# A change to a kernel

A Trainium2 kernel in raw Bass. Each change is traced through the code before it is run; then its result is given, and at the end why.

## The inputs

From the reference program:

~~~python
D_MODEL = 1024
BATCH = 1
SEQ = 256
DEPTH = 2
CHUNK = 64
Q_BLOCK = 128
ROPE_THETA = 500000.0
NORM_EPS = 1e-6
NEG_INF = -1e30
N_EVEN = (DEPTH + 1) // 2
N_ODD = DEPTH // 2
H_A = 8
Q_LORA = 256
KV_LORA = 128
NOPE_A = 64
ROPE_A = 32
V_A = 64
H_B = 8
DH_B = 64
ROT_B = DH_B // 4
H_IDX = 8
D_IDX = 32
ROT_IDX = D_IDX // 4
TOPK_MAX = 256
EVEN_SPLIT_SIZES = (Q_LORA, KV_LORA, ROPE_A, H_B * DH_B, H_B * DH_B, H_B * DH_B, H_IDX * D_IDX, D_IDX, H_IDX)
IN_EVEN = sum(EVEN_SPLIT_SIZES)
MIX_EVEN = H_A * V_A + H_B * DH_B
H_C = 8
DH_C = 64
ROT_C = DH_C // 4
IN_ODD = 3 * H_C * 2 * DH_C
MIX_ODD = H_C * 2 * DH_C
D_FF = 2816
N_EXP = 8
TOP_E = 2
D_FF_E = 3584
kernel_name = 'hybrid_mla_dsa_diffattn_moe_streaming'
_drawn_inputs = setup_inputs
def setup_inputs(seed: int = 0) -> dict:
    key = jax.random.key(seed)
    keys = jax.random.split(key, 32)
    kl = [keys[i] for i in range(32)]
    f32 = jnp.float32
    def w(i, shape, fan_in):
        return jax.random.normal(kl[i], shape, f32) * fan_in ** -0.5
    def gain(i, shape):
        return 1.0 + 0.02 * jax.random.normal(kl[i], shape, f32)
    E, O = N_EVEN, N_ODD
    return {
        'x': jax.random.normal(kl[0], (BATCH, SEQ, D_MODEL), f32),
        'ev_norm_mix': gain(1, (E, D_MODEL)),
        'ev_w_in': w(2, (E, D_MODEL, IN_EVEN), D_MODEL),
        'ev_g_q_lat': gain(3, (E, Q_LORA)),
        'ev_w_uq': w(4, (E, Q_LORA, H_A * (NOPE_A + ROPE_A)), Q_LORA),
        'ev_g_kv_lat': gain(5, (E, KV_LORA)),
        'ev_w_ukv': w(6, (E, KV_LORA, H_A * (NOPE_A + V_A)), KV_LORA),
        'ev_g_idx_k': gain(7, (E, D_IDX)),
        'ev_w_out': w(8, (E, MIX_EVEN, D_MODEL), MIX_EVEN),
        'ev_norm_ffn': gain(9, (E, D_MODEL)),
        'ev_w_gate': w(10, (E, D_MODEL, D_FF), D_MODEL),
        'ev_w_up': w(11, (E, D_MODEL, D_FF), D_MODEL),
        'ev_w_down': w(12, (E, D_FF, D_MODEL), D_FF),
        'od_norm_mix': gain(13, (O, D_MODEL)),
        'od_w_qkv': w(14, (O, D_MODEL, IN_ODD), D_MODEL),
        'od_lambda_q1': 0.1 * jax.random.normal(kl[15], (O, DH_C), f32),
        'od_lambda_k1': 0.1 * jax.random.normal(kl[16], (O, DH_C), f32),
        'od_lambda_q2': 0.1 * jax.random.normal(kl[17], (O, DH_C), f32),
        'od_lambda_k2': 0.1 * jax.random.normal(kl[18], (O, DH_C), f32),
        'od_g_sub': gain(19, (O, 2 * DH_C)),
        'od_w_out': w(20, (O, MIX_ODD, D_MODEL), MIX_ODD),
        'od_norm_ffn': gain(21, (O, D_MODEL)),
        'od_w_router': w(22, (O, D_MODEL, N_EXP), D_MODEL),
        'od_w_gate_e': w(23, (O, N_EXP, D_MODEL, D_FF_E), D_MODEL),
        'od_w_up_e': w(24, (O, N_EXP, D_MODEL, D_FF_E), D_MODEL),
        'od_w_down_e': w(25, (O, N_EXP, D_FF_E, D_MODEL), D_FF_E),
        'final_norm': gain(26, (D_MODEL,)),
    }
def setup_inputs(seed=0):
    import zlib
    import numpy as np
    out = dict(_drawn_inputs(seed))
    spreads = {}
    factors = {'ev_g_q_lat': 3.838,
     'od_norm_mix': 2.691,
     'final_norm': 22.131,
     'od_lambda_k1': 3.233,
     'od_lambda_k2': 5.143,
     'od_g_sub': 3.308,
     'od_norm_ffn': 3.071}
    for name, (base, spread) in spreads.items():
        noise = np.random.default_rng([zlib.crc32(name.encode()), seed]).standard_normal(out[name].shape)
        drawn = base * np.exp(spread * noise) if base else spread * noise
        out[name] = __import__('jax').numpy.asarray(drawn.astype(out[name].dtype))
    for name, factor in factors.items():
        out[name] = (out[name] * factor).astype(out[name].dtype)
    return out
~~~

## The kernel

This version passes the check below. Parts that the changes do not touch are left out, as marked.

~~~python
import math
from contextlib import ExitStack
import concourse.bass as bass
from concourse import mybir
ALU = mybir.AluOpType
ACT = mybir.ActivationFunctionType
AX = mybir.AxisListType
F32 = mybir.dt.float32
F32R = mybir.dt.float32r
I32 = mybir.dt.int32
U32 = mybir.dt.uint32
P = 128
S, D = 256, 1024
T = S // P
KC = D // P
EPS = 1e-6
# ... lines 17 to 19 left out
H = 8
NOPE, ROPE_A, V_A = 64, 32, 64
# ... lines 22 to 24 left out
D_FF, D_FF_E, N_EXP = 2816, 3584, 8
# ... lines 26 to 32 left out
RAW, HL = 7, 3
TW = 2048
# ... lines 35 to 40 left out
T_MOE = T_OUT1 + 4
AHEAD = 3
# ... lines 43 to 55 stand in the diff
def ffn_tiles(n):
# ... lines 57 to 66 left out
def job_tiles(n):
    if n == 0:
        return [0, 1], [2, 3], []
    b = 4 + 6 * (n - 1)
    if n < E_STEPS:
        return [b, b + 1], [b + 2, b + 3], [b + 4, b + 5]
    return [], [], [b, b + 1]
def trunk(nc, a):
    x_in, consts_in, rope_in, out = a["x"], a["consts"], a["rope"], a["out"]
    with ExitStack() as ctx:
        base = 16512
        limit = 229368
        def at(name, offset, shape, dt=F32):
            return nc.alloc_sbuf_tensor_at(name, shape, dt, offset=offset).ap()
        top = [base]
        def sb(name, shape, dt=F32):
            size = 4
            for n in shape[1:]:
                size *= n
            o = top[0]
            top[0] = (o + size + 31) // 32 * 32
            assert top[0] <= limit, (name, top[0])
            return at(name, o, shape, dt), o
        def sem(name):
            return ctx.enter_context(nc.semaphore(name))
        raw, _ = sb("raw", [P, RAW, TW])
        w_hi, _ = sb("w_hi", [P, HL, TW], F32R)
        w_lo, _ = sb("w_lo", [P, HL, TW], F32R)
        x, _ = sb("x_sb", [P, T, D])
        xt_hi, xt_at = sb("xt_hi", [P, KC, S], F32R)
        xt_lo, _ = sb("xt_lo", [P, KC, S], F32R)
        z, z_at = sb("z", [P, T, ZW])
        qa, qa_at = sb("qa", [P, T, H, NOPE + ROPE_A])
        ka, ka_at = sb("ka", [P, T, H, NOPE + ROPE_A])
        qk_t, qk_at = sb("qk_t", [P, 2, KC, S])
# ... lines 102 to 104 left out
        pt, _ = sb("pt", [P, 2, 2, P])
        cst, _ = sb("cst", [P, N_CONST])
        rope, _ = sb("rope_sb", [P, T, N_ROT])
        key_mask, _ = sb("key_mask", [P, T, S])
        gains, _ = sb("gains", [P, N_GAINS])
        stat, _ = sb("stat", [P, 96])
        sums, _ = sb("sums", [P, 64])
        peak, _ = sb("peak", [P, 4, 2])
# ... lines 113 to 120 stand in the diff
        lat_hi = at("lat_hi", qk_at, [P, 3, S], F32R)
        lat_lo = at("lat_lo", qk_at + 3072, [P, 3, S], F32R)
        qb_t = at("qb_t", xt_at + 4096, [P, 4, S])
        kb_t = at("kb_t", xt_at + 12288, [P, 4, S])
        ob_hi = at("ob_hi", qk_at, [P, 4, S], F32R)
# ... lines 126 to 138 left out
        xg_tok = at("xg_tok", xt_at + 8192, [P, D])
        zeros = at("zeros", qa_at, [P, D])
        gain_row = at("gain_row", idx_at, [P, D])
        y_hi = at("y_hi", qa_at, [P, D], F32R)
        y_lo = at("y_lo", qa_at + 4096, [P, D], F32R)
# ... lines 144 to 153 stand in the diff
        wr = at("wr", pr_at + 4096, [P, KC, N_EXP])
        wr_hi = at("wr_hi", pr_at + 4352, [P, KC, N_EXP], F32R)
        wr_lo = at("wr_lo", pr_at + 4608, [P, KC, N_EXP], F32R)
        final_gain = at("final_gain", pr_at, [P, D])
# ... lines 158 to 160 left out
        junk = at("junk", sc_at + 2048, [P, D])
        ident = cst[:, K_ID:K_ID + P]
        iota = cst[:, K_IOTA:K_IOTA + P]
        tri = cst[:, K_TRI:K_TRI + P]
        iota_e = cst[:, K_E:K_E + 8]
        ones, _ = sb("ones", [P, P])
        ones_r, _ = sb("ones_r", [P, P], F32R)
        tri_r, _ = sb("tri_r", [P, P], F32R)
        iota_1, _ = sb("iota_1", [P, P])
        chose_r, _ = sb("chose_r", [P, T, 8], F32R)
        hidden = [cst[:, K_HID:K_HID + P], cst[:, K_HID + P:K_HID + P + S]]
        B = [nc.alloc_psum_tensor(f"bank{i}", [P, 512], F32).ap() for i in range(8)]
# ... lines 173 to 179 left out
        tile_used = sem("tile_used")
# ... lines 181 to 183 left out
        squares = sem("squares")
        var_ready = sem("var_ready")
        root_ready = sem("root_ready")
# ... lines 187 to 190 left out
        inv_ready = sem("inv_ready")
# ... lines 192 to 194 left out
        o_t = sem("o_t")
        o_filled_hi = sem("o_filled_hi")
# ... lines 197 to 240 left out
        hi_gathered = sem("hi_gathered")
# ... lines 242 to 248 stand in the diff
        m_t = sem("m_t")
        m_thi = sem("m_thi")
        m_tlo = sem("m_tlo")
        sel_ready = sem("sel_ready")
# ... lines 253 to 255 left out
        sel_turned = sem("sel_turned")
        sel_t_ready = sem("sel_t_ready")
        y_hi_ready = sem("y_hi_ready")
        y_lo_ready = sem("y_lo_ready")
        scattered = sem("scattered")
        added = sem("added")
        late_landed = sem("late_landed")
        zeros_set = sem("zeros_set")
        rows_cleared = sem("rows_cleared")
        gain_row_landed = sem("gain_row_landed")
        rows_scaled = sem("rows_scaled")
# ... lines 267 to 273 stand in the diff
        w_in, w_out0, w_qkv, w_out1 = a["ev_w_in"][0], a["ev_w_out"][0], a["od_w_qkv"][0], a["od_w_out"][0]
# ... lines 275 to 318 left out
        def _(sp):
            sp.dma_start(x[:, :, :], x_in[0].rearrange("(b p) d -> p b d", p=P)).then_inc(x_landed, 16)
            for i, (chunks, width, src) in enumerate(PRE):
# ... lines 322 to 328 stand in the diff
                for n in range(E_STEPS + 1):
                    g, u, d = job_tiles(n)
                    srcs = [gate_w[:, 4 * k:4 * k + 4, 512 * n:512 * n + 512] for k in range(len(g))]
                    srcs += [up_w[:, 4 * k:4 * k + 4, 512 * n:512 * n + 512] for k in range(len(u))]
# ... lines 333 to 339 stand in the diff
                            s = (T_MOE + i) % RAW
                            sp.wait_ge(lo_ready, j * JOB + T_MOE + i - RAW + 1)
# ... lines 342 to 361 stand in the diff
        def _(act):
            act.dma_start(cst[:, :], consts_in).then_inc(cst_landed, 16)
            act.dma_start(gain_rows[G_MIX0:G_MIX0 + 8, :], a["ev_norm_mix"][0].rearrange("(c p) -> c p", p=P)).then_inc(mix_landed, 16)
            def hi_part(i, size=None):
                size = size_of[i] if size is None else size
                act.wait_ge(raw_landed[i % RAW], 16 * (i // RAW + 1))
                if i >= HL:
                    act.wait_ge(tile_used, i - HL + 1)
                act.activation(w_hi[:, i % HL, 0:size], raw[:, i % RAW, 0:size], ACT.Copy).then_inc(hi_ready, 1)
            def job_hi(j, i):
                g = T_MOE + i
                act.wait_ge(raw_landed[g % RAW], j * (16 * JOB // RAW) + 16 * (g // RAW + 1))
                act.wait_ge(tile_used, j * JOB + g - HL + 1)
                act.activation(w_hi[:, g % HL, :], raw[:, g % RAW, :], ACT.Copy).then_inc(hi_ready, 1)
            counts = {"squares": 0, "var": 0}
            def token_squares(col):
                for b in range(T):
                    if b:
                        act.wait_ge(squares, counts["squares"])
                    act.activation(junk, x[:, b], ACT.Square, scale=1.0 / 32, accum_out=stat[:, col + b:col + b + 1])\
                       .then_inc(squares, 1)
                    counts["squares"] += 1
            def root(c0, n):
                counts["var"] += 1
                act.wait_ge(var_ready, counts["var"])
                act.activation(stat[:, c0:c0 + n], stat[:, c0:c0 + n], ACT.Sqrt).then_inc(root_ready, 1)
# ... lines 388 to 675 left out
            for b in range(T):
                act.wait_ge(xn_split_lo, b + 1)
                act.activation(xn[:, b], xn[:, b], ACT.Copy, scale=stat[:, 6 + b:7 + b]).then_inc(rows_scaled, 1)
            act.wait_ge(chosen, 2)
            act.activation(moe_s[:, 32:34], moe_s[:, 32:34], ACT.Exp).then_inc(gate_exp, 1)
            def take_next(j):
                act.wait_ge(tile_used, j * JOB + T_MOE + job_tiles(E_STEPS - 1)[1][-1] + 1)
                for k in range(2):
# ... lines 684 to 694 stand in the diff
                        if i >= AHEAD:
                            job_hi(j, i)
                    if g:
                        act.wait_ge(tile_used, j * JOB + T_MOE + g[-1] + 1)
                        if n:
                            act.wait_ge(m_h, j * E_STEPS + n)
# ... lines 701 to 707 stand in the diff
                           .then_inc(m_thi, 1)
                    if n == E_STEPS:
                        job_hi(j, d[1])
# ... lines 711 to 729 stand in the diff
                    ("ev_norm_ffn", G_FFN0, 8), ("od_norm_mix", G_MIX1, 8), ("od_g_sub", G_SUB, 1),
# ... lines 731 to 734 left out
            pool.dma_start(g_idx, a["ev_g_idx_k"].to_broadcast([P, D_IDX])).then_inc(small_landed, 16)
            for k, name in enumerate(("od_lambda_q1", "od_lambda_k1", "od_lambda_q2", "od_lambda_k2")):
                pool.dma_start(lam_in[:, k], a[name].to_broadcast([P, DH])).then_inc(small_landed, 16)
            pool.memset(ones[:, :], 1.0).then_inc(ones_set, 1)
# ... lines 739 to 743 left out
            def rotate(qk, n):
# ... lines 745 to 755 left out
                pool.tensor_tensor(x1, x1, t2, ALU.subtract)
                pool.tensor_tensor(x2, x2, t1, ALU.add).then_inc(qk_roped, 1)
            rotate(z[:, :, Q_B:V_B].rearrange("p b (n d) -> p b n d", n=2 * H), 2 * H)
            pool.wait_ge(x_added, 1)
            pool.memset(zeros, 0.0).then_inc(zeros_set, 1)
# ... lines 761 to 766 stand in the diff
# ... lines 767 to 769 left out
            for n in range(2 * H):
# ... lines 771 to 773 left out
                pool.tensor_scalar(p_1, p_1, stat[:, COEF + n:COEF + n + 1], None, ALU.mult).then_inc(weighed, 1)
                pool.wait_ge(weighed, n + 1)
                pool.tensor_tensor(p_0, p_0, p_1, ALU.add).then_inc(mixed, 1)
# ... lines 777 to 782 left out
            pool.dma_start(final_gain[:, :], a["final_norm"].rearrange("(o d) -> o d", o=1).to_broadcast([P, D]))\
                .then_inc(late_landed, 16)
            pool.dma_start(gain_row, a["od_norm_ffn"].to_broadcast([P, D])).then_inc(gain_row_landed, 16)
            pool.wait_ge(rows_scaled, T)
            pool.wait_ge(rows_known, 1)
            pool.wait_ge(rows_cleared, 16 * COLS)
            for b in range(T):
# ... lines 790 to 795 stand in the diff
            def link(ins):
                steps[0] += 1
                ins.then_inc(v_step, 1)
                dve.wait_ge(v_step, steps[0])
            def lo_part(i):
                size = size_of[i]
                dve.wait_ge(hi_ready, i + 1)
                dve.tensor_tensor(w_lo[:, i % HL, 0:size], raw[:, i % RAW, 0:size], w_hi[:, i % HL, 0:size].bitcast(F32),
                                  ALU.subtract).then_inc(lo_ready, 1)
            def job_lo(j, i):
                g = T_MOE + i
                dve.wait_ge(hi_ready, j * JOB + g + 1)
                dve.tensor_tensor(w_lo[:, g % HL, :], raw[:, g % RAW, :], w_hi[:, g % HL, :].bitcast(F32), ALU.subtract)\
                   .then_inc(lo_ready, 1)
            counts = {"squares": 0, "root": 0, "chunks": 0, "inverse": 0}
            def inverse_root(c0, n, squared, scale=1.0):
                counts["squares"] += squared
                dve.wait_ge(squares, counts["squares"])
                dve.tensor_scalar(stat[:, c0:c0 + n], stat[:, c0:c0 + n], scale, EPS, ALU.mult, ALU.add).then_inc(var_ready, 1)
                counts["root"] += 1
                dve.wait_ge(root_ready, counts["root"])
                dve.reciprocal(stat[:, c0:c0 + n], stat[:, c0:c0 + n]).then_inc(inv_ready, 1)
                counts["inverse"] += 1
                dve.wait_ge(inv_ready, counts["inverse"])
# ... lines 820 to 1147 left out
            turn(18, 2, lambda g: turn_c(1, 0, g))
            head_norm(0, 2)
            turn(20, 2, lambda g: turn_c(1, 1, g))
            lo_part(T_OUT1)
            dve.wait_ge(rows_cleared, 16 * COLS)
            def beside_second(i):
                if i == 1:
                    qkv_unit(5)
                elif i == 2:
# ... lines 1157 to 1170 left out
            dve.tensor_scalar(iota_1, iota, 1.0, None, ALU.add).then_inc(iota_ready, 1)
            dve.wait_ge(wr_split, 4)
            dve.tensor_tensor(wr_lo[:, :, :], wr[:, :, :], wr_hi[:, :, :].bitcast(F32), ALU.subtract).then_inc(wr_split_lo, 1)
# ... lines 1174 to 1176 left out
            def gain_rows_of(b):
                dve.wait_ge(x_added, 6 + 2 * b)
                dve.tensor_tensor(xn[:, b], x[:, b], gain_row, ALU.mult).then_inc(rows_gained, 1)
            gain_rows_of(0)
            fill_block(0, lambda c: G_FFN1 + c)
# ... lines 1182 to 1193 stand in the diff
                    e = dve.tensor_tensor(xg_lo[:, 4 * k:4 * k + 4, :], B[1 + 2 * k].rearrange("p (c t) -> p c t", c=4),
                                          xg_hi[:, 4 * k:4 * k + 4, :].bitcast(F32), ALU.subtract)
                e.then_inc(xg_lo_ready, 1)
            def small(c, n=16):
                return moe_s[:, c:c + n]
# ... lines 1199 to 1208 stand in the diff
                link(dve.max(top[:, b], lg[:, b]))
                link(dve.max_index(top_i[:, b], top[:, b], lg[:, b]))
                link(dve.tensor_copy(pick[:, b], top_i[:, b, 0:2]))
                dve.tensor_scalar(pick_0[:, b], iota_e, pick[:, b, 0:1], None, ALU.is_equal)
                link(dve.tensor_scalar(tmp[:, b], iota_e, pick[:, b, 1:2], None, ALU.is_equal))
                dve.tensor_tensor(chose_r[:, b], pick_0[:, b], tmp[:, b], ALU.add).then_inc(chosen, 1)
# ... lines 1215 to 1220 left out
            chose = chose_r[:, :, :].bitcast(F32)
# ... lines 1222 to 1225 left out
            for b in range(T):
                one = dve.tensor_scalar(sel[:, b, :], iota_1, spot[:, b, 0:1], None, ALU.is_equal)
            one.then_inc(sel_ready, 1)
            for b in range(T):
                dve.wait_ge(xn_split, b + 1)
# ... lines 1231 to 1294 stand in the diff
                    if d:
                        dve.wait_ge(m_thi, j * E_STEPS + n)
# ... lines 1297 to 1342 stand in the diff
                pe.matmul(out_ap, l_hi, r_hi, start=first, stop=False)
                pe.matmul(out_ap, l_hi, r_lo, start=False, stop=False)
                return pe.matmul(out_ap, l_lo, r_hi, start=False, stop=last)
# ... lines 1346 to 1798 left out
            def gather_first(part, half):
# ... lines 1800 to 1803 left out
                m.then_inc(hi_gathered if part is xn_hi else gathered, 1)
            def turn_next(j):
                pe.wait_ge(x_rows_landed, j * 16 + 16)
                for half in range(2):
# ... lines 1808 to 1815 stand in the diff
            pe.wait_ge(sel_ready, 1)
# ... lines 1817 to 1819 left out
# ... lines 1820 to 1828 stand in the diff
                        pe.wait_ge(hi_ready, j * JOB + g + 1)
# ... lines 1830 to 1832 left out
                        pe.wait_ge(lo_ready, j * JOB + g + 1)
# ... lines 1834 to 1836 left out
                        m.then_inc(tile_used, 1)
                def turn_h(n):
# ... lines 1839 to 1846 stand in the diff
                pe.wait_ge(xg_lo_ready, j + 1)
                for n in range(E_STEPS + 1):
                    g, u, d = job_tiles(n)
                    if g:
# ... lines 1851 to 1858 stand in the diff
                        if n:
                            pe.wait_ge(m_h, j * E_STEPS + n)
# ... lines 1861 to 1866 stand in the diff
# ... lines 1867 to 1869 left out
                            pe.wait_ge(lo_ready, j * JOB + k + 1)
                            for c in range(4):
                                m = with_lo(B[5 + half][:, :], ht_hi[:, c, turned(n - 1)], lo_of(k, c, 512), n == E_STEPS and c == 3)
# ... lines 1873 to 1892 stand in the diff
# ... lines 1893 to 1919 left out
    return c, np.concatenate(r, axis=1).astype(np.float32)
# ... lines 1921 to 1936 left out
~~~

## The check

Each version is built for the chip and then run in the instruction-level simulator with its race detector on. The run must end, and the outputs must be finite and agree with the reference within bounds. A version can fail by a data race, a semaphore race, a deadlock, NaN or inf, wrong values, a read of memory that it has not written, or a refusal by the build. The simulator fills memory that was never written with NaN and refuses most reads of bytes that still belong to an earlier tile.

## Change 1, to the kernel above

~~~diff
--- before.py
+++ after.py
@@ -43,13 +43,15 @@
 E_STEPS = D_FF_E // 512
 JOB = 6 * E_STEPS
 MAX_OVER = 3
-COLS = N_EXP + MAX_OVER + 1
-SLOTS = COLS * P
+COLS = N_EXP + MAX_OVER
+SLOTS = (COLS + 1) * P
+EMPTY = COLS * P
+LAST = N_EXP - 1
 FILL_FFN, FILL_QKV, FILL_MOE = 8, 24, 40
 QKV_COLS = [0, 1024, 2048, 512, 1536, 2560]
 NEXT_X = 20
 assert JOB % RAW == 0 and JOB % HL == 0
-COEF, RECIP_1, HEAD_MS, LAM, NEG_LAM = 16, 32, 64, 80, 84
+COEF, RECIP_1, HEAD_MS, LAM, NEG_LAM, LAST_MS = 16, 32, 64, 80, 84, 88
 G_MIX0, G_QL, G_KV, G_FFN0, G_MIX1, G_SUB, G_FFN1, N_GAINS = 0, 8, 10, 11, 19, 27, 28, 36
 K_ID, K_IOTA, K_TRI, K_HID, K_E, N_CONST = 0, 128, 256, 384, 768, 776
 R_16, R_8, R_4, N_ROT = 0, 32, 48, 56
@@ -113,8 +115,9 @@
         recip, _ = sb("recip", [P, 8])
         top8, _ = sb("top8", [P, 8])
         over, _ = sb("over", [P, 5], I32)
-        rows, _ = sb("rows", [P, 2 * T], U32)
+        rows, _ = sb("rows", [P, 4 * T], U32)
         x_rows = nc.dram_tensor("x_rows", [SLOTS, D], F32, kind="Internal").ap()
+        y_rows = nc.dram_tensor("y_rows", [SLOTS, D], F32, kind="Internal").ap()
         xn = at("xn", z_at + 16384, [P, T, D])
         sg = at("sg", z_at, [P, T, 512])
         hh = at("hh", z_at + 4096, [P, T, 512])
@@ -144,10 +147,9 @@
         sel = at("sel", qa_at + 8192, [P, T, P], F32R)
         sel_t = at("sel_t", qa_at + 9216, [P, S], F32R)
         ident_r = at("ident_r", qa_at + 10240, [P, P], F32R)
-        place = at("place", qa_at + 10752, [P, T, COLS])
-        gate = at("gate", qa_at + 10752 + 96, [P, T, COLS])
-        place_now = at("place_now", qa_at + 10944, [P, T])
-        gate_now = at("gate_now", qa_at + 10976, [P, T])
+        y = at("y", qa_at, [P, D])
+        y_got = at("y_got", qk_at, [P, 2 * T, D])
+        gained = at("gained", xt_at + 8192, [P, 512])
         moe_s = at("moe_s", pr_at + 4928, [P, 240])
         top_i = at("top_i", pr_at + 4864, [P, T, 8], U32)
         over_s = at("over_s", sc_at + 1024, [P, 144])
@@ -242,7 +244,10 @@
         rows_gained = sem("rows_gained")
         gate_exp = sem("gate_exp")
         places = sem("places")
-        place_copied = sem("place_copied")
+        y_out = sem("y_out")
+        y_stored = sem("y_stored")
+        y_rows_known = sem("y_rows_known")
+        y_got_landed = sem("y_got_landed")
         routed = sem("routed")
         m_silu = sem("m_silu")
         m_h = sem("m_h")
@@ -267,7 +272,9 @@
         rows_known = sem("rows_known")
         rows_sent = sem("rows_sent")
         x_rows_landed = sem("x_rows_landed")
+        half_gained = sem("half_gained")
         done = sem("done")
+        done_1 = sem("done_1")
         stored = sem("stored")
         def col_tile(w, half, c0, width):
             return w.rearrange("(c p) f -> p c f", p=P)[:, 4 * half:4 * half + 4, c0:c0 + width]
@@ -322,7 +329,7 @@
                 if i >= RAW:
                     sp.wait_ge(lo_ready, i - RAW + 1)
                 sp.dma_start(slot(raw, i % RAW, chunks, width), src).then_inc(raw_landed[i % RAW], 16)
-            def load(j, e, wanted):
+            def load(j, e, wanted, last=False):
                 gate_w = a["od_w_gate_e"][0, bass.ds(e, 1)].rearrange("o (c p) f -> p (o c) f", p=P)
                 up_w = a["od_w_up_e"][0, bass.ds(e, 1)].rearrange("o (c p) f -> p (o c) f", p=P)
                 down_w = a["od_w_down_e"][0, bass.ds(e, 1)].rearrange("o (c p) f -> p (o c) f", p=P)
@@ -333,7 +340,7 @@
                     srcs += [down_w[:, 4 * n - 4:4 * n, 512 * k:512 * k + 512] for k in range(len(d))]
                     for i, src in zip(g + u + d, srcs):
                         if i in wanted:
-                            if i == NEXT_X:
+                            if i == NEXT_X and not last:
                                 sp.wait_ge(rows_sent, 16 * 2 * T)
                                 sp.wait_ge(gathered, j * 2 + 2)
                                 sp.dma_start(xg_tok, x_rows[bass.ds((j + 1) * P, P)]).then_inc(x_rows_landed, 16)
@@ -342,20 +349,20 @@
                             sp.dma_start(slot(raw, s, 4, 512), src).then_inc(raw_landed[s], 16)
             head, rest = range(2), range(2, JOB)
             load(0, 0, head)
-            with sp.Fori(0, N_EXP - 1) as j:
+            with sp.Fori(0, LAST - 1) as j:
                 load(j, j, rest)
                 load(j + 1, j + 1, head)
-            load(N_EXP - 1, N_EXP - 1, rest)
-            sp.wait_ge(routed, 1)
+            load(LAST - 1, LAST - 1, rest)
+            sp.wait_ge(routed, 2)
             n_over = sp.value_load(over[0:1, 0:1], min_val=0, max_val=MAX_OVER)
-            load(N_EXP, sp.value_load(over[0:1, 1:2], min_val=0, max_val=N_EXP - 1), head)
+            load(LAST, sp.value_load(over[0:1, 1:2], min_val=0, max_val=N_EXP - 1), head)
             with sp.If(n_over > 0):
                 with sp.Fori(0, n_over) as i:
-                    load(i + N_EXP, sp.value_load(over[0:1, bass.ds(i + 1, 1)], min_val=0, max_val=N_EXP - 1), rest)
-                    load(i + (N_EXP + 1), sp.value_load(over[0:1, bass.ds(i + 2, 1)], min_val=0, max_val=N_EXP - 1), head)
-            load(n_over + N_EXP, 0, range(2, AHEAD))
+                    load(i + LAST, sp.value_load(over[0:1, bass.ds(i + 1, 1)], min_val=0, max_val=N_EXP - 1), rest)
+                    load(i + N_EXP, sp.value_load(over[0:1, bass.ds(i + 2, 1)], min_val=0, max_val=N_EXP - 1), head)
+            load(n_over + LAST, LAST, rest, last=True)
             for b in range(T):
-                sp.wait_ge(done, b + 1)
+                sp.wait_ge(done if b == 0 else done_1, 2 - b)
                 sp.dma_start(out[0].rearrange("(b p) d -> b p d", p=P)[b], x[:, b]).then_inc(stored, 16)
             sp.wait_ge(stored, 16 * T)
         @block.scalar
@@ -684,11 +691,7 @@
                     act.wait_ge(gathered, j * 2 + 2 + k + 1)
                     act.activation(xg_hi[:, 4 * k:4 * k + 4, :], B[1 + 2 * k].rearrange("p (c t) -> p c t", c=4), ACT.Copy)\
                        .then_inc(xg_hi_ready, 1)
-            def take_turned(j):
-                act.wait_ge(sel_turned, j + 1)
-                act.activation(sel_t[:, :], B[7][:, 0:S], ACT.Copy).then_inc(sel_t_ready, 1)
-            take_turned(0)
-            def job(j):
+            def job(j, last=False):
                 for n in range(E_STEPS + 1):
                     g, u, d = job_tiles(n)
                     for i in g + u:
@@ -701,7 +704,8 @@
                         act.activation(sg[:, 0], B[0][:, :], ACT.Silu).then_inc(m_silu, 1)
                     if n == E_STEPS:
                         job_hi(j, d[0])
-                        take_next(j)
+                        if not last:
+                            take_next(j)
                     if d:
                         act.wait_ge(m_t, j * E_STEPS + n)
                         act.activation(ht_hi[:, :, turned(n - 1)], B[4].rearrange("p (c t) -> p c t", c=4), ACT.Copy)\
@@ -711,19 +715,42 @@
                     elif d:
                         for i in d:
                             job_hi(j, i)
+                    if last and n == 4:
+                        act.wait_ge(sel_turned, 1)
+                        act.activation(sel_t[:, :], B[7][:, 0:S], ACT.Copy).then_inc(sel_t_ready, 1)
+            def leave(j):
+                act.wait_ge(y_stored, j * 16 + 16)
                 for i in range(AHEAD):
                     if i:
                         act.wait_ge(tile_used, j * JOB + T_MOE + JOB - 2 + i)
-                        act.activation(y_hi[:, 512 * (i - 1):512 * i], B[4 + i][:, :], ACT.Copy).then_inc(y_hi_ready, 1)
+                        act.activation(y[:, 512 * (i - 1):512 * i], B[4 + i][:, :], ACT.Copy).then_inc(y_out, 1)
                     job_hi(j + 1, i)
-                take_turned(j + 1)
+                act.wait_ge(y_out, j * 2 + 4)
+                act.dma_start(y_rows[bass.ds(j * P, P)], y).then_inc(y_stored, 16)
             act.wait_ge(routed, 1)
             n_over = act.value_load(over[0:1, 0:1], min_val=0, max_val=MAX_OVER)
-            with act.Fori(0, n_over + N_EXP) as j:
+            with act.Fori(0, n_over + LAST) as j:
                 job(j)
-            act.wait_ge(added, n_over * 4 + 4 * N_EXP + 1)
-            token_squares(14)
-            root(14, 2)
+                leave(j)
+            end = n_over + LAST
+            job(end, last=True)
+            act.activation(stat[:, 92:93], ones[:, 0:1], ACT.Sqrt)
+            act.wait_ge(y_stored, end * 16 + 16)
+            for k in range(2):
+                act.wait_ge(tile_used, end * JOB + T_MOE + JOB - 1 + k)
+                act.activation(y_hi[:, 512 * k:512 * k + 512], B[5 + k][:, :], ACT.Copy).then_inc(y_hi_ready, 1)
+            for k in range(4):
+                b, half = k % 2, k // 2
+                act.wait_ge(added, k + 1)
+                if half:
+                    act.wait_ge(squares, counts["squares"] - 1)
+                act.activation(junk[:, 512 * b:512 * b + 512], x[:, b, 512 * half:512 * half + 512], ACT.Square, scale=1.0 / 32,
+                               accum_out=stat[:, LAST_MS + k:LAST_MS + k + 1]).then_inc(squares, 1)
+                counts["squares"] += 1
+            root(LAST_MS, 2)
+            act.wait_ge(inv_ready, 9)
+            act.wait_ge(half_gained, 1)
+            act.activation(x[:, 0, 0:512], gained, ACT.Copy, scale=stat[:, LAST_MS:LAST_MS + 1]).then_inc(done, 1)
         @block.gpsimd
         def _(pool):
             gain_names = [("ev_g_q_lat", G_QL, 2), ("ev_g_kv_lat", G_KV, 1),
@@ -761,6 +788,7 @@
             pool.wait_ge(zeros_set, 1)
             for k in range(COLS):
                 pool.dma_start(x_rows[k * P:k * P + P], zeros).then_inc(rows_cleared, 16)
+            pool.dma_start(y_rows[EMPTY:EMPTY + 1], zeros[0:1]).then_inc(y_stored, 16)
             def rotate_unit(k):
                 c0 = QKV_COLS[k]
                 pool.wait_ge(unit_out[11 + k], 2)
@@ -790,6 +818,12 @@
                 for k in range(2):
                     pool.indirect_dma_start(x_rows, bass.IndirectOffsetOnAxis(ap=rows[:, 2 * b + k:2 * b + k + 1], axis=0), xn[:, b], None)\
                         .then_inc(rows_sent, 16)
+            pool.wait_ge(y_rows_known, 1)
+            n_over = pool.value_load(over[0:1, 0:1], min_val=0, max_val=MAX_OVER)
+            pool.wait_ge(y_stored, n_over * 16 + 16 * (LAST + 1))
+            for k in range(2 * T):
+                pool.indirect_dma_start(y_got[:, k], None, y_rows, bass.IndirectOffsetOnAxis(ap=rows[:, 2 * T + k:2 * T + k + 1], axis=0))\
+                    .then_inc(y_got_landed, 16)
         @block.vector
         def _(dve):
             steps = [0]
@@ -1182,12 +1216,6 @@
             add_out(1, 1)
             gain_rows_of(1)
             fill_block(1, lambda c: G_FFN1 + c)
-            def select(j):
-                dve.tensor_copy(place_now[:, :], place[:, :, bass.ds(j, 1)].rearrange("p b o -> p (b o)")).then_inc(place_copied, 1)
-                dve.wait_ge(place_copied, j)
-                for b in range(T):
-                    e = dve.tensor_scalar(sel[:, b, :], iota, place_now[:, b:b + 1], None, ALU.is_equal)
-                e.then_inc(sel_ready, 1)
             def take_next(j):
                 for k in range(2):
                     dve.wait_ge(xg_hi_ready, j * 2 + 2 + k + 1)
@@ -1199,10 +1227,9 @@
             def pair(c):
                 return small(c).rearrange("p (b e) -> p b e", b=T)
             lg, top, gap, pick = pair(0), pair(16), small(32, 2), small(40, 4).rearrange("p (b k) -> p b k", b=T)
-            chose, mix, tmp, spot, pick_0 = pair(48), pair(64), pair(80), pair(96), pair(184)
-            cnt, ov, cum, rank, number = (small(c, 8) for c in (112, 120, 128, 136, 168))
+            tmp, spot, pick_0 = pair(80), pair(96), pair(184)
+            ov, cum, rank, number, last_at = (small(c, 8) for c in (120, 128, 136, 168, 176))
             this, over_e = (over_s[:, c:c + 24].rearrange("p (o e) -> p o e", o=MAX_OVER) for c in (0, 24))
-            over_place, over_gate = (over_s[:, c:c + 48].rearrange("p (b o e) -> p b o e", b=T, o=MAX_OVER) for c in (48, 96))
             def two_best(b):
                 dve.wait_ge(logits, b + 1)
                 link(dve.tensor_copy(lg[:, b], B[b][:, 0:8]))
@@ -1231,64 +1258,77 @@
                 dve.scalar_tensor_tensor(xn_lo[:, b], xn[:, b], stat[:, 6 + b:7 + b], xn_hi[:, b].bitcast(F32),
                                          ALU.mult, ALU.subtract).then_inc(xn_split_lo, 1)
             dve.wait_ge(counted, 1)
-            link(dve.tensor_copy(cnt, B[5][:, 0:8]))
+            link(dve.tensor_scalar(ov, B[5][:, 0:8], float(P), None, ALU.is_gt))
+            link(dve.tensor_tensor_scan(cum, ones[:, 0:8], ov, 0.0, ALU.mult, ALU.add))
+            dve.tensor_copy(over[:, 0:1], cum[:, 7:8]).then_inc(routed, 1)
             for b in range(T):
                 link(dve.scalar_tensor_tensor(spot[:, b], B[6 + b][:, 0:8], 1.0, chose[:, b], ALU.add, ALU.mult))
-            link(dve.tensor_scalar(ov, cnt, float(P), None, ALU.is_gt))
-            link(dve.tensor_tensor_scan(cum, ones[:, 0:8], ov, 0.0, ALU.mult, ALU.add))
-            link(dve.tensor_tensor(rank, cum, ov, ALU.mult))
-            link(dve.memset(number, 0.0))
-            dve.tensor_copy(number[:, 0:1], cum[:, 7:8])
-            for o in range(MAX_OVER):
-                one = dve.tensor_scalar(this[:, o], rank, float(o + 1), None, ALU.is_equal)
-            link(one)
-            link(dve.tensor_tensor(over_e, this, iota_e.unsqueeze(1).to_broadcast([P, MAX_OVER, 8]), ALU.mult))
-            link(dve.tensor_reduce(number[:, 1:1 + MAX_OVER], over_e, AX.X, ALU.add))
-            dve.tensor_copy(over[:, :], number[:, 0:5]).then_inc(routed, 1)
+            dve.wait_ge(routed, 1)
+            n_over = dve.value_load(over[0:1, 0:1], min_val=0, max_val=MAX_OVER)
             for k in range(2):
                 dve.wait_ge(gathered, k + 1)
                 one = dve.tensor_copy(xg_lo[:, 4 * k:4 * k + 4, :], B[2 * k].rearrange("p (c t) -> p c t", c=4))
             one.then_inc(xg_lo_ready, 1)
             job_lo(0, 2)
-            link(dve.memset(place[:, :, :], -1.0))
-            link(dve.memset(gate[:, :, :], 0.0))
-            link(dve.tensor_scalar(place[:, :, 0:8], spot, -1.0, None, ALU.add))
-            dve.wait_ge(gate_exp, 1)
-            link(dve.tensor_scalar(small(34, 2), gap, 1.0, None, ALU.add))
-            link(dve.reciprocal(small(36, 2), small(34, 2)))
-            for b in range(T):
-                link(dve.scalar_tensor_tensor(mix[:, b], tmp[:, b], moe_s[:, 32 + b:33 + b], pick_0[:, b], ALU.mult, ALU.add))
-                link(dve.tensor_scalar(mix[:, b], mix[:, b], moe_s[:, 36 + b:37 + b], None, ALU.mult))
-            dve.tensor_copy(gate[:, :, 0:8], mix)
-            for b in range(T):
-                dve.tensor_tensor(over_place[:, b], this, spot[:, b].unsqueeze(1).to_broadcast([P, MAX_OVER, 8]), ALU.mult)
-                one = dve.tensor_tensor(over_gate[:, b], this, mix[:, b].unsqueeze(1).to_broadcast([P, MAX_OVER, 8]), ALU.mult)
+            link(dve.tensor_tensor(rank, cum, ov, ALU.mult))
+            for o in range(MAX_OVER):
+                one = dve.tensor_scalar(this[:, o], rank, float(o + 1), None, ALU.is_equal)
             link(one)
-            dve.tensor_reduce(place[:, :, N_EXP:N_EXP + MAX_OVER], over_place, AX.X, ALU.add)
-            link(dve.tensor_reduce(gate[:, :, N_EXP:N_EXP + MAX_OVER], over_gate, AX.X, ALU.add))
-            link(dve.tensor_scalar(place[:, :, N_EXP:N_EXP + MAX_OVER], place[:, :, N_EXP:N_EXP + MAX_OVER], -1.0 - P, None, ALU.add))
+            link(dve.tensor_tensor(over_e, this, iota_e.unsqueeze(1).to_broadcast([P, MAX_OVER, 8]), ALU.mult))
+            dve.memset(number[:, MAX_OVER:MAX_OVER + 1], 0.0)
+            dve.tensor_reduce(number[:, 0:MAX_OVER], over_e, AX.X, ALU.add)
+            link(dve.tensor_scalar(last_at[:, 0:MAX_OVER + 1], iota[:, 0:MAX_OVER + 1], cum[:, 7:8], float(LAST), ALU.is_equal, ALU.mult))
+            dve.tensor_tensor(over[:, 1:MAX_OVER + 2], number[:, 0:MAX_OVER + 1], last_at[:, 0:MAX_OVER + 1], ALU.add).then_inc(routed, 1)
             first_row, moved = small(144, 8), small(152, 8)
             row_of, moved_of = pair(200), over_s[:, 0:16].rearrange("p (b e) -> p b e", b=T)
             row_at = small(216, 2 * T)
-            dve.tensor_scalar(first_row, iota_e, float(P), -1.0, ALU.mult, ALU.add)
-            link(dve.tensor_tensor(moved, rank, iota_e, ALU.subtract))
-            link(dve.tensor_scalar(moved, moved, float(P), float((N_EXP - 2) * P), ALU.mult, ALU.add))
+            link(dve.tensor_scalar(first_row, iota_e, float(P), -1.0, ALU.mult, ALU.add))
+            link(dve.scalar_tensor_tensor(first_row[:, LAST:N_EXP], cum[:, 7:8], float(P), first_row[:, LAST:N_EXP], ALU.mult, ALU.add))
+            link(dve.scalar_tensor_tensor(moved, rank, float(P), first_row, ALU.mult, ALU.subtract))
             for b in range(T):
-                dve.scalar_tensor_tensor(moved_of[:, b], spot[:, b], float(P), moved, ALU.is_gt, ALU.mult)
-                link(dve.tensor_tensor(row_of[:, b], spot[:, b], first_row, ALU.add))
+                dve.tensor_tensor(row_of[:, b], spot[:, b], first_row, ALU.add)
+            link(dve.tensor_scalar(moved, moved, float((N_EXP - 3) * P - 1), None, ALU.add))
+            for b in range(T):
+                one = dve.scalar_tensor_tensor(moved_of[:, b], spot[:, b], float(P), moved, ALU.is_gt, ALU.mult)
+            link(one)
             link(dve.tensor_tensor(row_of, row_of, moved_of, ALU.add))
-            for b in range(T):
-                for k, one in enumerate((pick_0, tmp)):
-                    link(dve.tensor_tensor_reduce(moved_of[:, b], one[:, b], row_of[:, b], 1.0, 0.0, ALU.mult, ALU.add,
-                                                  row_at[:, 2 * b + k:2 * b + k + 1]))
-            dve.tensor_copy(rows[:, :], row_at).then_inc(rows_known, 1)
-            dve.wait_ge(routed, 1)
-            dve.engine_nop().then_inc(added, 1)
-            def job(j):
+            def pick_rows():
+                for b in range(T):
+                    for k, one in enumerate((pick_0, tmp)):
+                        link(dve.tensor_tensor_reduce(moved_of[:, b], one[:, b], row_of[:, b], 1.0, 0.0, ALU.mult, ALU.add,
+                                                      row_at[:, 2 * b + k:2 * b + k + 1]))
+            pick_rows()
+            dve.tensor_copy(rows[:, 0:2 * T], row_at).then_inc(rows_known, 1)
+            def rows_to_add():
+                spot_7, row_7 = spot[:, :, LAST], row_of[:, :, LAST]
+                absent = small(112, 2)
+                link(dve.tensor_scalar(absent, row_7, -1.0, float(EMPTY), ALU.mult, ALU.add))
+                link(dve.scalar_tensor_tensor(absent, spot_7, float(P), absent, ALU.is_le, ALU.mult))
+                link(dve.tensor_tensor(row_7, row_7, absent, ALU.add))
+                pick_rows()
+                dve.tensor_copy(rows[:, 2 * T:4 * T], row_at).then_inc(y_rows_known, 1)
+            gate_0, gate_1, gate_7, part_7 = (small(c, 2) for c in (36, 38, 44, 46))
+            def gates():
+                dve.wait_ge(gate_exp, 1)
+                link(dve.tensor_scalar(small(34, 2), gap, 1.0, None, ALU.add))
+                link(dve.reciprocal(gate_0, small(34, 2)))
+                link(dve.tensor_tensor(gate_1, gate_0, gap, ALU.mult))
+                dve.tensor_tensor(gate_7, gate_0, pick_0[:, :, LAST], ALU.mult)
+                link(dve.tensor_tensor(part_7, gate_1, tmp[:, :, LAST], ALU.mult))
+                link(dve.tensor_tensor(gate_7, gate_7, part_7, ALU.add))
+            def select_last():
+                for b in range(T):
+                    one = dve.tensor_scalar(sel[:, b, :], iota_1, spot[:, b, LAST:N_EXP], None, ALU.is_equal)
+                one.then_inc(sel_ready, 1)
+            def add_rows(b, k):
+                dve.wait_ge(y_got_landed, 16 * 2 * T)
+                link(dve.scalar_tensor_tensor(x[:, b], y_got[:, 2 * b + k], small(36 + 2 * k + b, 1), x[:, b], ALU.mult, ALU.add))
+            def job(j, last=False):
+                early = job_tiles(1)[0][0]
                 for n in range(E_STEPS + 1):
                     g, u, d = job_tiles(n)
                     for i in g + u:
-                        if i >= AHEAD:
+                        if i >= AHEAD and i != early:
                             job_lo(j, i)
                     if n == E_STEPS:
                         job_lo(j, d[0])
@@ -1297,46 +1337,63 @@
                         dve.tensor_tensor(ht_lo[:, :, turned(n - 1)], B[4].rearrange("p (c t) -> p c t", c=4),
                                           ht_hi[:, :, turned(n - 1)].bitcast(F32), ALU.subtract).then_inc(m_tlo, 1)
                     if n == E_STEPS:
-                        take_next(j)
+                        if not last:
+                            take_next(j)
                         job_lo(j, d[1])
                     elif d:
                         for i in d:
                             job_lo(j, i)
+                    if n == 0:
+                        job_lo(j, early)
                     if g:
                         dve.wait_ge(tile_used, j * JOB + T_MOE + u[-1] + 1)
                         dve.wait_ge(m_silu, j * E_STEPS + n + 1)
                         if n:
                             dve.wait_ge(m_t, j * E_STEPS + n)
                         dve.tensor_tensor(hh[:, 0], sg[:, 0], B[2][:, :], ALU.mult).then_inc(m_h, 1)
-                    if n == 3:
-                        dve.wait_ge(sel_turned, j + 1)
-                        dve.tensor_copy(gate_now[:, :], gate[:, :, bass.ds(j, 1)].rearrange("p b o -> p (b o)"))
-                        select(j + 1)
-                for k in range(2):
-                    dve.wait_ge(y_hi_ready, j * 2 + k + 1)
-                    dve.tensor_tensor(y_lo[:, 512 * k:512 * k + 512], B[5 + k][:, :],
-                                      y_hi[:, 512 * k:512 * k + 512].bitcast(F32), ALU.subtract).then_inc(y_lo_ready, 1)
-                    if k == 0:
-                        job_lo(j + 1, 0)
-                for k in range(4):
-                    b, half = k % 2, k // 2
-                    part = x[:, b, 512 * half:512 * half + 512]
-                    dve.wait_ge(scattered, j * 4 + k + 1)
-                    if k == 0:
-                        dve.wait_ge(added, j * 4 + 1)
-                    dve.scalar_tensor_tensor(part, B[SCATTER_BANKS[k]][:, :], gate_now[:, b:b + 1], part, ALU.mult, ALU.add)\
-                       .then_inc(added, 1)
-                    if k == 0:
-                        job_lo(j + 1, 1)
-                job_lo(j + 1, 2)
-            n_over = dve.value_load(over[0:1, 0:1], min_val=0, max_val=MAX_OVER)
-            with dve.Fori(0, n_over + N_EXP) as j:
+                    if last:
+                        if n == 0:
+                            rows_to_add()
+                        elif n == 1:
+                            select_last()
+                        elif n == 2:
+                            gates()
+                        elif n < 7:
+                            add_rows(*divmod(n - 3, 2))
+            dve.engine_nop().then_inc(y_out, 2)
+            with dve.Fori(0, n_over + LAST) as j:
                 job(j)
-            inverse_root(14, 2, 2)
+                for i in range(AHEAD):
+                    job_lo(j + 1, i)
+            job(n_over + LAST, last=True)
             dve.wait_ge(late_landed, 32)
-            for b in range(T):
-                dve.scalar_tensor_tensor(x[:, b], x[:, b], stat[:, 14 + b:15 + b], final_gain[:, :], ALU.mult, ALU.mult)\
-                   .then_inc(done, 1)
+            def add_scattered(k):
+                b, half = k % 2, k // 2
+                part = x[:, b, 512 * half:512 * half + 512]
+                dve.wait_ge(scattered, k + 1)
+                dve.scalar_tensor_tensor(part, B[SCATTER_BANKS[k]][:, :], gate_7[:, b:b + 1], part, ALU.mult, ALU.add).then_inc(added, 1)
+            for k in range(2):
+                dve.wait_ge(y_hi_ready, k + 1)
+                dve.tensor_tensor(y_lo[:, 512 * k:512 * k + 512], B[5 + k][:, :],
+                                  y_hi[:, 512 * k:512 * k + 512].bitcast(F32), ALU.subtract).then_inc(y_lo_ready, 1)
+                if k == 0:
+                    add_scattered(0)
+            for k in range(1, 4):
+                add_scattered(k)
+            dve.wait_ge(added, 4)
+            dve.tensor_tensor(gained, x[:, 0, 0:512], final_gain[:, 0:512], ALU.mult).then_inc(half_gained, 1)
+            counts["squares"] += 4
+            dve.wait_ge(squares, counts["squares"])
+            mean = stat[:, LAST_MS:LAST_MS + 2]
+            dve.scalar_tensor_tensor(mean, mean, EPS, stat[:, LAST_MS + 2:LAST_MS + 4], ALU.add, ALU.add).then_inc(var_ready, 1)
+            counts["root"] += 1
+            dve.wait_ge(root_ready, counts["root"])
+            dve.reciprocal(mean, mean).then_inc(inv_ready, 1)
+            counts["inverse"] += 1
+            dve.wait_ge(inv_ready, counts["inverse"])
+            dve.scalar_tensor_tensor(x[:, 0, 512:], x[:, 0, 512:], stat[:, LAST_MS:LAST_MS + 1], final_gain[:, 512:], ALU.mult, ALU.mult)\
+               .then_inc(done, 1)
+            dve.scalar_tensor_tensor(x[:, 1], x[:, 1], stat[:, LAST_MS + 1:LAST_MS + 2], final_gain, ALU.mult, ALU.mult).then_inc(done_1, 1)
         @block.tensor
         def _(pe):
             def three(out_ap, l_hi, l_lo, r_hi, r_lo, first, last):
@@ -1808,8 +1865,8 @@
                     for c in range(4 * half, 4 * half + 4):
                         m = pe.transpose(B[1 + 2 * half][:, (c % 4) * P:(c % 4 + 1) * P], xg_tok[:, c * P:c * P + P], ident)
                     m.then_inc(gathered, 1)
-            def turn_sel(j):
-                pe.wait_ge(sel_ready, j + 1)
+            def turn_sel():
+                pe.wait_ge(sel_ready, 2)
                 for b in range(T):
                     m = pe.matmul(B[7][:, b * P:b * P + P], sel[:, b, :], ident_r[:, :], start=True, stop=True)
                 m.then_inc(sel_turned, 1)
@@ -1820,9 +1877,7 @@
             pe.wait_ge(xn_split_lo, 2)
             for half in range(2):
                 gather_first(xn_lo, half)
-            pe.wait_ge(routed, 1)
-            turn_sel(0)
-            def job(j):
+            def job(j, last=False):
                 def products(tiles, bank):
                     for k, i in enumerate(tiles):
                         g = T_MOE + i
@@ -1839,8 +1894,6 @@
                     pe.wait_ge(m_h, j * E_STEPS + n + 1)
                     if n:
                         pe.wait_ge(m_tlo, j * E_STEPS + n)
-                    else:
-                        pe.wait_ge(added, j * 4 + 1)
                     for c in range(4):
                         m = pe.transpose(B[4][:, c * P:c * P + P], hh[:, 0, c * P:c * P + P], ident)
                     m.then_inc(m_t, 1)
@@ -1851,8 +1904,10 @@
                         if n:
                             pe.wait_ge(m_silu, j * E_STEPS + n)
                         products(g, 0)
-                    if n == 5:
+                    if n == 5 and not last:
                         turn_next(j)
+                    if n == 3 and last:
+                        turn_sel()
                     if d and n < E_STEPS:
                         turn_h(n - 1)
                     if u:
@@ -1861,6 +1916,8 @@
                         products(u, 2)
                     if d:
                         pe.wait_ge(m_tlo, j * E_STEPS + n)
+                        if n == 1:
+                            pe.wait_ge(y_out, j * 2 + 2)
                         for half, i in enumerate(d):
                             k = T_MOE + i
                             pe.wait_ge(hi_ready, j * JOB + k + 1)
@@ -1873,20 +1930,20 @@
                             m.then_inc(tile_used, 1)
                             if n == E_STEPS - 1 and half == 0:
                                 turn_h(n)
-                pe.wait_ge(sel_t_ready, j + 1)
-                for k in range(4):
-                    b, half = k % 2, k // 2
-                    pe.wait_ge(y_lo_ready, j * 2 + half + 1)
-                    for part in (y_hi, y_lo):
-                        m = pe.matmul(B[SCATTER_BANKS[k]][:, :], sel_t[:, b * P:b * P + P], part[:, 512 * half:512 * half + 512],
-                                      start=(part is y_hi), stop=(part is y_lo))
-                    m.then_inc(scattered, 1)
-                pe.wait_ge(added, j * 4 + 2)
-                turn_sel(j + 1)
             pe.wait_ge(xg_hi_ready, 2)
+            pe.wait_ge(routed, 1)
             n_over = pe.value_load(over[0:1, 0:1], min_val=0, max_val=MAX_OVER)
-            with pe.Fori(0, n_over + N_EXP) as j:
+            with pe.Fori(0, n_over + LAST) as j:
                 job(j)
+            job(n_over + LAST, last=True)
+            pe.wait_ge(sel_t_ready, 1)
+            for k in range(4):
+                b, half = k % 2, k // 2
+                pe.wait_ge(y_lo_ready, half + 1)
+                for part in (y_hi, y_lo):
+                    m = pe.matmul(B[SCATTER_BANKS[k]][:, :], sel_t[:, b * P:b * P + P], part[:, 512 * half:512 * half + 512],
+                                  start=(part is y_hi), stop=(part is y_lo))
+                m.then_inc(scattered, 1)
     return nc
 SCATTER_BANKS = [7, 4, 5, 6]
 def turn_bank(g):
~~~

### Trace

1. Hunks in order.
   - Constants: `COLS` 12→11, `SLOTS` stays 1536, `EMPTY`=1408, `LAST`=7, `LAST_MS`=88.
   - Buffers: `rows` widened, `y_rows` in DRAM, `y` at `qa_at`, `y_got` at `qk_at`, `gained` at `xt_at + 8192`; place/gate tiles go.
   - New semaphores: `y_out`, `y_stored`, `y_rows_known`, `y_got_landed`, `half_gained`, `done_1`.
   - SP: expert 7 runs last, after the overflow jobs.
   - ACT: `leave` stores each job's rows; new tail.
   - Pool: zero row of `y_rows`, then four gathers.
   - DVE: new routing arithmetic, `early` tile, row adds in the last job, new tail.
   - PE: one `turn_sel`, scatter only after the last job, `y_out` wait at `n == 1`.

2. Row arithmetic. `first_row` is 128e-1, plus 128·n_over for e=7. `moved` = 128·rank - first_row + 639. For an overflowing token with spot 129 and rank 1, the row is 129+128+639 = 896 = 7·128, the first row of job 7. For e=7 not overflowing with n_over=3, spot 1 gives 1280, job 10, the last. The largest block is 10, and `x_rows` clears blocks 0..10. No read reaches block 11.

3. Expert numbers. `over[1+k] = number[k] + last_at[k]`, with `last_at` 7 where k equals n_over. With n_over=0, `over[1]`=7; with 3, `over[4]`=0+7. SP loads head and rest of the same expert: `load(6, rest)`, `load(7, over[1], head)`, loop rests from `over[i+1]`, final rest of expert 7. `over[:, 0:1]` is loaded by engines while columns 1..4 are written later, so the bytes are disjoint. SP needs the others and waits `routed` 2. That agrees.

4. Do scratch columns collide? `gate_0..part_7` take 36..39 and 44..47, `pick` takes 40..43, `last_at` 176..183, `absent` 112..113 (old `cnt`). `moved_of` reuses `this`, whose last reader `over_e` is linked earlier. Stat 88..92 fits in 96. No collision.

5. `y_out`. DVE's nop gives 2 before its loop. PE at job 0 n=1 waits 2, ACT adds 2 in `leave(0)` to 4, PE at job 1 waits 4; with j=9, PE waits 20 and the last job, 10, waits 22. ACT can only add after PE's final `tile_used` of that job, so each threshold has one set of increments. The nop also follows DVE's reads of B[5..7] in the strict FIFO. The Trainium skill names 1 for compute increments; it does not say that an increment of 2 is refused.

6. B[4] without the removed `added` wait: PE at n=7 already waited `m_tlo` (j+1)·7, after both readers. At job 0 `turn_h(0)` waits `m_h` 1, which DVE issues after all routing. Closed. B[1], B[3] are protected by `xg_lo_ready` j+1 for j >= 1, and in job 0 by `xg_hi_ready` 2.

7. `early` = 4. DVE takes low parts 3, 4, then 5, keeping the order of `lo_ready`. Can job_lo(4) before `m_h` lock? ACT's hi(4) follows Silu(0), which needs tile 1 used; hi(4) itself needs tile 1 used. Neither needs `m_h` of n=0. PE's tiles 2 and 3 have their parts. No cycle.

8. `y_stored`. Pool's zero row gives 16; ACT at j=0 waits 16 before writing `y` over `zeros`, at j=1 waits 32, and at the end `end*16+16`. Pool waits n_over·16+128 = 16+16·(n_over+7), the full count. Increments are sequential, so partial DMA completions cannot mix. Every gathered row is in a stored block or is row 1408, which is zero.

9. Does the extra zero-row DMA read `zeros` beyond the cover of `rows_cleared`? That count covers only the 11 `x_rows` stores, and `dve.wait_ge(rows_cleared, 16 * COLS)` lets DVE proceed. Another write to the first 4096 bytes of `qa_at` after that point and before ACT's `y_stored` wait could be unordered with this read. The Trainium skill says DMAs on one engine do not complete in order. Among printed aliases only `y` and `y_hi` occupy those bytes, and both wait `y_stored`; `sel` starts at +8192 and `y_lo` at +4096. Lines 126-138 are left out, so an unseen alias remains a risk.

10. Tail of the loop. `leave(j)` for the job's end: tile_used +41 frees B[5], +42 frees B[6]; hi(j+1,0..2) pairs with DVE's three `job_lo(j+1,i)`. The final job has no successor, and SP loads none. `x_rows` loads and `turn_next` both run n_over+7 times.

11. Last job. DVE: rows at n=0, `select_last` at n=1 (`sel_ready` 2), gates at n=2, adds at n=3..6 with `divmod` giving (0,0),(0,1),(1,0),(1,1). Gate columns 36+2k+b match `gate_0`, `gate_1`. Expert 7 with spot ≤128 goes to the zero row and is added by the scatter with `gate_7`; spot >128 keeps its stored row. Neither omission nor double count. PE turns `sel` at n=3, ACT copies B[7] at n=4; Pool's gathers need `y_rows_known` and the previous stores only. No cycle.

12. `y_got` covers 16384 bytes, equal to `qk_t`. Old printed aliases there are `lat_hi`, `lat_lo` and `ob_hi`; the first two belong to the first layer, `ob_hi` to both. Unseen aliases cannot be settled.

13. Scatter. k=0 needs `sel_t_ready`, freeing B[7]; k=2 and 3 need `y_lo_ready` 2, after both engines read B[5] and B[6]. DVE's `add_scattered(0)` sits between the two `y_lo` parts and needs only the first. `added` starts at 0 now that the nop is gone.

14. Norm. Squares land in 88 (b0), 89 (b1), 90, 91; the mean sums 88+90 and 89+91 plus EPS. `junk` halves are guarded by `squares` count minus one. Output: `done` receives one from ACT and one from DVE, SP waits 2; `done_1` waits 1. ACT overwrites x[:,0,0:512] after `half_gained`.

15. `act.wait_ge(inv_ready, 9)` is a literal. It must equal DVE's total of inverse roots; the calls are in left-out lines. Printed evidence gives no contrary count.

16. Weighed: all printed counts and rows agree, and no failure follows from printed lines. The riskiest new access is the pool read of `zeros[0:1]`, closed against `y` by `act.wait_ge(y_stored, j * 16 + 16)`; if an unseen alias is written earlier, it would be a data race. The forecast is a pass, with that race second.

Verdict before the run: it passes the check (chance of passing: 64 in 100).

### Result

The version failed with a data race.

~~~text
RaceCondition: Single-core race (core 0)
WRITE(oc_hi_84) without proper synchronization with prior op READ(zeros_96) that updates y_stored to 16, but this WRITE only waited on y_stored >= 0. The prior op is SDMA packets on SWDGE queue 0 (qPoolDynamic) engines 0,1,2,3,4,5,6,7,8,9,10,11,12,13,14,15 (#23 on engine 0).
Prior Instruction I-2688 :  PL DMACopy out=[dt.float32@y_rows_set+1441792:[[64, 16], [1, 1], [1, 64]]] in=[dt.float32@zeros_96_set:[[1024, 1], [64, 16], [1, 64]]] queue=qPoolDynamic mode=Copy oob_is_err=True cce_op=AluOpType.bypass single_packet=False ant_dge_precooked=False  update:S[y_stored]+=16
Current Instruction I-1894 : ACT Activation wait:S[o_t]>=5 out=[dt.float32r@oc_hi_84_set:[[1024, 128], [256, 4], [1, 128]]] in=[dt.float32@bank1_set:[[512, 128], [1, 512]], 0, dt.float32@gains_66_set+27:[[36, 128], [1, 1]], 0] func=ActivationFunctionType.Copy  update:S[o_filled_hi]++1
~~~

## Trying a fix

Step 9 named this: the `y_stored` update of 16 in the message is the zero-row DMA's, and ACT's write of `oc_hi_84` is the unseen alias, waiting `o_t` but `y_stored` >= 0. DVE's `rows_cleared` wait omits that read; `dve.wait_ge(y_stored, 16)` beside it supplies the order.

~~~diff
--- before.py
+++ after.py
@@ -1185,4 +1185,5 @@
             lo_part(T_OUT1)
             dve.wait_ge(rows_cleared, 16 * COLS)
+            dve.wait_ge(y_stored, 16)
             def beside_second(i):
                 if i == 1:
~~~

The unchanged clears of `x_rows` read the same `zeros`, and DVE's wait likely orders them before the `oc_hi` write, so the added wait should order the zero-row read the same way. No deadlock is expected, because Pool issues that DMA directly after the clears. Later `y_stored` increments come from ACT after its own wait for 16. The remaining risks are the literal 9 on `inv_ready` and an unseen alias under `y_got`. Chance of passing: 77 in 100.

The patched version stopped with an error in the simulator.

~~~text
RuntimeError: Attempt to update semaphore #197 y_stored but it's being used by a software dma
~~~

### A second try, on top of the first

The first patch fell short: the race report is gone, and a second fault shows that it hid. The simulator refuses an update of #197 `y_stored` because a software DMA uses it. The change lets Pool's zero-row `dma_start` add 16 to `y_stored`, and `leave` has ACT's `dma_start` into `y_rows` add 16 to it too. By the Trainium skill's DMA page, Pool's DMAs get their descriptors from software and ACT's from hardware, so two kinds of DMA update one semaphore. The printed thresholds count both, hence the extra 16. The zero row needs its own semaphore, waited by DVE before the `oc_hi` reuse and by Pool before the gathers, and each `y_stored` threshold falls by 16. Reusing `rows_cleared` would alter counts that a left-out wait might use.

~~~diff
--- before.py
+++ after.py
@@ -247,4 +247,5 @@
         y_out = sem("y_out")
         y_stored = sem("y_stored")
+        y_row_cleared = sem("y_row_cleared")
         y_rows_known = sem("y_rows_known")
         y_got_landed = sem("y_got_landed")
@@ -720,5 +721,5 @@
                         act.activation(sel_t[:, :], B[7][:, 0:S], ACT.Copy).then_inc(sel_t_ready, 1)
             def leave(j):
-                act.wait_ge(y_stored, j * 16 + 16)
+                act.wait_ge(y_stored, j * 16)
                 for i in range(AHEAD):
                     if i:
@@ -736,5 +737,5 @@
             job(end, last=True)
             act.activation(stat[:, 92:93], ones[:, 0:1], ACT.Sqrt)
-            act.wait_ge(y_stored, end * 16 + 16)
+            act.wait_ge(y_stored, end * 16)
             for k in range(2):
                 act.wait_ge(tile_used, end * JOB + T_MOE + JOB - 1 + k)
@@ -789,5 +790,5 @@
             for k in range(COLS):
                 pool.dma_start(x_rows[k * P:k * P + P], zeros).then_inc(rows_cleared, 16)
-            pool.dma_start(y_rows[EMPTY:EMPTY + 1], zeros[0:1]).then_inc(y_stored, 16)
+            pool.dma_start(y_rows[EMPTY:EMPTY + 1], zeros[0:1]).then_inc(y_row_cleared, 16)
             def rotate_unit(k):
                 c0 = QKV_COLS[k]
@@ -821,5 +822,6 @@
             pool.wait_ge(y_rows_known, 1)
             n_over = pool.value_load(over[0:1, 0:1], min_val=0, max_val=MAX_OVER)
-            pool.wait_ge(y_stored, n_over * 16 + 16 * (LAST + 1))
+            pool.wait_ge(y_row_cleared, 16)
+            pool.wait_ge(y_stored, n_over * 16 + 16 * LAST)
             for k in range(2 * T):
                 pool.indirect_dma_start(y_got[:, k], None, y_rows, bass.IndirectOffsetOnAxis(ap=rows[:, 2 * T + k:2 * T + k + 1], axis=0))\
@@ -1185,5 +1187,5 @@
             lo_part(T_OUT1)
             dve.wait_ge(rows_cleared, 16 * COLS)
-            dve.wait_ge(y_stored, 16)
+            dve.wait_ge(y_row_cleared, 16)
             def beside_second(i):
                 if i == 1:
~~~

`y_stored` now takes 16 from each of the n_over + 7 ACT stores and nothing else, which matches ACT's wait before it writes `y` for job j's store, its wait at the end and Pool's total. ACT's first write of `y` follows `routed`, which DVE raises after its wait for the zero row. One more semaphore is taken. Unrun code after the first `leave`, the literal 9 and unseen aliases of `y_got` remain the risks. Chance of passing: 76 in 100.

The patched version passed the check.

The run confirms that the race and the refusal are both gone; the patched version was not run on a chip. The patch cures both: DVE again waits for all twelve reads of `zeros`, as before the change, and `y_stored` counts only ACT's stores. It gives up no part of the change, only one more semaphore. Placing the `oc_hi` reuse behind DVE's wait rested on left-out lines. Pool's wait on `y_row_cleared` was not tested alone.

## Why change 1 failed

The rule is that the next write of a buffer must be ordered after a DMA's read of it, most simply by a wait, before that write, that counts the DMA's full increment. Before the change, all twelve reads of `zeros` incremented `rows_cleared`, and `16 * COLS` asked for 192. With `COLS` at 11 it asks for 176: the twelfth clear of `x_rows` is gone, and the new read for the zero row of `y_rows` increments `y_stored`, which DVE does not wait for.

The second rule comes from the simulator: a semaphore that a software DMA uses is not to be updated from elsewhere. Pool's copy and ACT's stores therefore need one semaphore each.

A chip could be harmed by the race (not run): the completion of the eleven clears says nothing about the read of a DMA issued after them, and nothing else printed makes ACT's write wait for that read. Row 1408 could then hold attention values, which tokens whose expert-7 pick points at `EMPTY` would add.

The trace in hindsight. Step 9 asked the right question, and saw that `rows_cleared` covers "only the 11 `x_rows` stores", but then leaned on the printed aliases: "Among printed aliases only `y` and `y_hi` occupy those bytes". It did say that an unseen alias in the left-out lines "remains a risk", and the fault came from one. Even that list was short: `qa`, 6144 bytes at `qa_at`, lies there too.

The printed wait `dve.wait_ge(rows_cleared, 16 * COLS)` stands long before the MoE jobs, and Pool makes its own `rows_cleared` wait before scattering to `x_rows`. DVE's wait therefore likely guards the bytes of `zeros` against a following write, whoever the writer is.

Step 16 rightly named this access as the riskiest and put a race with an unseen alias second; its error was to forecast a pass all the same.

Step 8 added up the increments of `y_stored` correctly but did not ask who makes them. It set Pool's 16 beside ACT's and missed the second fault, which the first try's wait kept and its run exposed. Its "row 1408, which is zero" also rests on the unchecked order.

Step 5 is inexact: ACT's first `y_out` increment of a job follows the 41st of its 42 `tile_used` counts, and only the second follows the final one, though the thresholds still hold.

To carry over. When a change adds a DMA read of a shared buffer, find the existing wait that releases that buffer and check that the new read's increment is in its count, or that another wait before the next write counts it, as in the patch; a wait placed well before the printed reuse is evidence of an earlier writer. Then list every updater of the semaphore that the new DMA uses: one used by a software DMA should not also be updated by a hardware one.
